# A change to a kernel

A Trainium2 kernel in Tile. Each change is traced through the code before it is run; then its result is given, and at the end why.

## The inputs

From the reference program:

~~~python
D_MODEL = 2048
BATCH = 1
SEQ = 256
DEPTH = 2
N_MIXERS = 4
HEAD_DIM = 128
N_HEADS = D_MODEL // HEAD_DIM
N_KV_HEADS = 4
GROUP = N_HEADS // N_KV_HEADS
INNER = N_HEADS * HEAD_DIM
KV_WIDTH = N_KV_HEADS * HEAD_DIM
IDX_HEADS = 16
IDX_DIM = 64
DSA_TOPK = 256
MOBA_BLOCK = 256
MOBA_TOPK = 3
RET_HEADS = 8
RET_QK_DIM = D_MODEL // RET_HEADS
RET_V_DIM = 2 * RET_QK_DIM
RET_INNER = RET_HEADS * RET_V_DIM
RET_CHUNK = 128
Q_BLOCK = 128
ROPE_THETA = 10000.0
EPS = 1e-6
NEG = -1e30
A_WIDTHS = (INNER, KV_WIDTH, KV_WIDTH, INNER, IDX_HEADS * IDX_DIM, IDX_DIM, IDX_HEADS)
B_WIDTHS = (INNER, KV_WIDTH, KV_WIDTH, INNER)
C_WIDTHS = (RET_HEADS * RET_QK_DIM, RET_HEADS * RET_QK_DIM, RET_INNER, RET_INNER)
D_WIDTHS = (INNER, INNER, INNER, INNER, N_HEADS)
DEPTH_2 = 1
NSA_HEADS = 8
NSA_KV_HEADS = 2
NSA_GROUP = NSA_HEADS // NSA_KV_HEADS
NSA_DIM = NSA_HEADS * HEAD_DIM
NSA_KV_DIM = NSA_KV_HEADS * HEAD_DIM
CMP_BLOCK = 32
CMP_STRIDE = 16
SEL_BLOCK = 64
SEL_TOPK = 16
def setup_inputs(seed=0):
    out = dict(first_inputs(seed))
    for name, value in second_inputs(seed + 1).items():
        if name != "x":
            out[name + "_2"] = value
    return out
def setup_inputs(seed=0):
    import zlib
    import numpy as np
    out = dict(_drawn_inputs(seed))
    spreads = {}
    factors = {'a_norm': 2.769,
     'a_q_norm': 8.0,
     'a_k_norm': 8.0,
     'b_norm': 8.0,
     'b_q_norm': 8.0,
     'b_k_norm': 8.0,
     'norm1_w_2': 17.15,
     'dn_norm_w_2': 60.224,
     'cmp_pe_k_2': 200.0,
     'cmp_pe_v_2': 200.0,
     'norm2_w_2': 31.648,
     'norm_f_w_2': 21.952,
     'cmp_w1_k_2': 14.158,
     'cmp_w2_k_2': 14.779,
     'cmp_w1_v_2': 4.279,
     'cmp_w2_v_2': 3.425}
    for name, (base, spread) in spreads.items():
        noise = np.random.default_rng([zlib.crc32(name.encode()), seed]).standard_normal(out[name].shape)
        drawn = base * np.exp(spread * noise) if base else spread * noise
        out[name] = __import__('jax').numpy.asarray(drawn.astype(out[name].dtype))
    for name, factor in factors.items():
        out[name] = (out[name] * factor).astype(out[name].dtype)
    return out
~~~

## The kernel

This version passes the check below. Parts that the changes do not touch are left out, as marked.

~~~python
import math
from collections import deque
from contextlib import ExitStack
import numpy as np
import concourse.bass as bass
import concourse.tile as tile
from concourse import mybir
from concourse._compat import with_exitstack
F32 = mybir.dt.float32
F32R = mybir.dt.float32r
AF = mybir.ActivationFunctionType
ALU = mybir.AluOpType
AX = mybir.AxisListType
P = 128
T = 256
D = 2048
EPS = 1e-6
NEG = -1e30
SCALE = 128.0 ** -0.5
D_FF = 5632
class Kern:
# ... lines 22 to 27 stand in the diff
        self.credit = {}
        self.later = []
# ... lines 30 to 36 stand in the diff
        self.flip = not self.flip
        b = self.sb.tile([P, 2, 512], F32, tag="hi" if self.flip else "lo", bufs=8, name=name)
        return [b[:, 0], b[:, 1]]
    def small(self, n, name):
        if n <= 8:
            return self.sb.tile([P, n], F32, tag="small", bufs=64, name=name)
        return self.sb.tile([P, n], F32, tag="mid", bufs=6, name=name)
# ... lines 44 to 50 stand in the diff
        self.later.append([n, fn])
    def flush(self, until=lambda: False):
        while self.later and not until():
            self.later.pop(0)[1]()
    def step(self, chain):
# ... lines 56 to 76 left out
    def need(self, name):
        self.flush()
        while name not in self.finished:
            chain = next(c for c in self.bg if any(n == name for n, _ in self.bg[c]))
            self.step(chain)
            self.flush()
    @staticmethod
    def ready(*conds):
        while not all(c() for c in conds):
            yield
    def gemm(self, xT, W, c0, n, evac, ng=4):
# ... lines 88 to 97 stand in the diff
                wl = self.sb.tile([P, 2, n], F32R, tag="wl", bufs=3, name="wl")
                nc.scalar.copy(wh, raw[:, 2 * h:2 * h + 2])
                nc.vector.tensor_tensor(wl, raw[:, 2 * h:2 * h + 2], wh.bitcast(F32), ALU.subtract)
                for c in range(2):
                    kc = 2 * h + c
                    first = g == 0 and kc == 0
                    last = g == ng - 1 and kc == 3
                    for t in range(2):
                        o = pt[t][:, :n]
                        xh = hi[:, kc, t * P:(t + 1) * P]
                        xl = lo[:, kc, t * P:(t + 1) * P]
                        nc.tensor.matmul(o, xh, wh[:, c], start=first, stop=False)
                        nc.tensor.matmul(o, xh, wl[:, c], start=False, stop=False)
                        nc.tensor.matmul(o, xl, wh[:, c], start=False, stop=last)
                    self.tick()
        for t in range(2):
            evac(t, pt[t][:, :n])
    def new_T(self):
        hi = self.sb.tile([P, 4, T], F32R, tag="hi", bufs=8, name="hi")
        lo = self.sb.tile([P, 4, T], F32R, tag="lo", bufs=8, name="lo")
        return hi, lo
    def to_T(self, src, gain=None, scale=None):
        nc = self.nc
        hi, lo = self.new_T()
        for h in range(2):
            tp = self.bank("tp").rearrange("p (c n) -> p c n", c=2)
            for c in range(2):
                for t in range(2):
                    nc.tensor.transpose(tp[:, c, t * P:(t + 1) * P], src(t, 2 * h + c), self.ident)
            if gain is None:
                sl = slice(2 * h, 2 * h + 2)
                if scale is None:
                    nc.scalar.copy(hi[:, sl], tp)
                    nc.vector.tensor_tensor(lo[:, sl], tp, hi[:, sl].bitcast(F32), ALU.subtract)
                else:
                    nc.scalar.activation(hi[:, sl], tp, AF.Copy, scale=scale)
                    nc.vector.scalar_tensor_tensor(lo[:, sl], tp, scale, hi[:, sl].bitcast(F32),
                                                   ALU.mult, ALU.subtract)
            else:
                for c in range(2):
                    k = 2 * h + c
                    g = gain[:, k:k + 1]
                    nc.scalar.activation(hi[:, k], tp[:, c], AF.Copy, scale=g)
                    nc.vector.scalar_tensor_tensor(lo[:, k], tp[:, c], g, hi[:, k].bitcast(F32),
# ... lines 142 to 148 stand in the diff
        v = self.small(n, "rsqv")
        g.tensor_scalar(v, in_, mul, eps, ALU.mult, ALU.add)
        g.tensor_tensor(out, v, self.mhalf[:, :n], ALU.pow)
    def square_sum(self, in_, accum, w=512):
        self.nc.scalar.activation(self.junk()[:, :w], in_, AF.Square, accum_out=accum)
    def norm_rstd(self, ss, dst=None):
        if dst is None:
            dst = [[self.small(1, f"rstd{i}{t}") for t in range(2)] for i in range(3)]
        for t in range(2):
            s = self.small(1, "nsum")
            self.nc.vector.tensor_reduce(s, ss[t], AX.X, ALU.add)
            v = dst[0][t]
            self.rsq(v, s, 1.0 / D, 1)
# ... lines 162 to 164 left out
    def rope4(self, o, x, tC, tS, scal=None, heads=4, hd=128):
# ... lines 166 to 171 left out
        Cb = tC[:, None, :].to_broadcast([P, heads, hd])
        if scal is None:
# ... lines 174 to 176 left out
        for a, b in ((0, half), (half, 0)):
            Sb = tS[:, None, a:a + half].to_broadcast([P, heads, half])
            if scal is None:
# ... lines 180 to 184 left out
    def trans4(self, src, dst, scale=None, n=4, eng=None):
        nc = self.nc
        b = self.bank("tr")
        for h in range(n):
            nc.tensor.transpose(b[:, h * P:(h + 1) * P], src[:, h * P:(h + 1) * P], self.ident)
        if scale is not None:
            nc.scalar.activation(dst, b[:, :n * P], AF.Copy, scale=scale)
        else:
            nc.scalar.copy(dst, b[:, :n * P])
    def setup(self):
        nc, d, sb = self.nc, self.d, self.sb
        self.ident = sb.tile([P, P], F32, name="ident")
        nc.sync.dma_start(self.ident, d["c_ident"])
        self.causal = sb.tile([P, 256], F32, name="causal")
        nc.gpsimd.dma_start(self.causal, d["c_causal"])
        self.mhalf = sb.tile([P, 8], F32, name="mhalf")
# ... lines 201 to 215 stand in the diff
        for i, k in enumerate(("b_norm", "norm1_w_2", "norm2_w_2")):
            nc.gpsimd.dma_start(g1[16 * i:16 * i + 16, :], d[k].rearrange("a (k p) -> (a k) p", p=P))
        def post():
            b = self.bank("gt")
            nc.tensor.transpose(b[:, 0:48], g1[:48, :], self.ident[:48, :48])
            nc.vector.tensor_copy(self.gT[:, 16:64], b[:, 0:48])
        self.defer(16, post)
    def gains2(self):
        nc, d, sb = self.nc, self.d, self.sb
        g1 = self.w2("g1")
        nc.gpsimd.dma_start(g1[:96, :P], d["conv_w_2"].rearrange("a k b (c p) -> (a k b c) p", p=P))
        nc.gpsimd.dma_start(g1[:32, P:2 * P], d["cmp_pe_k_2"][0])
        nc.gpsimd.dma_start(g1[32:64, P:2 * P], d["cmp_pe_v_2"][0])
        nc.gpsimd.dma_start(g1[64:65, P:2 * P], d["dn_norm_w_2"])
        b = self.bank("gt")
        nc.tensor.transpose(b[:, 0:96], g1[:96, :P], self.ident[:96, :96])
        nc.tensor.transpose(b[:, 96:161], g1[:65, P:2 * P], self.ident[:65, :65])
        cols = sb.tile([P, 164], F32, name="cols2")
        nc.vector.tensor_copy(cols[:, :161], b[:, :161])
# ... lines 235 to 251 stand in the diff
        self.nc.gpsimd.dma_start(r, self.d[name])
        return r
    def attn_qprep(self, t, ps, tabs, r, r2, st):
        ssq = self.small(4, "ssq")
        for h in range(4):
            self.square_sum(ps[:, h * P:(h + 1) * P], ssq[:, h:h + 1], P)
        q = self.w2("qr")
        self.rope4(q, ps, tabs[:, 0, t, 0], tabs[:, 0, t, 1])
        sc = self.small(4, f"qsc{t}")
        self.rsq(sc, ssq, r2[t], 4)
        self.nc.gpsimd.tensor_scalar(sc, sc, r[t], SCALE, ALU.mult, ALU.mult)
        qT = self.w2(f"qT{t}")
        def post():
            self.trans4(q, qT)
            st[t] = (qT, sc)
        self.defer(1, post)
# ... lines 268 to 274 left out
    def attn_group(self, st, kT, v, mask, o):
        nc = self.nc
        yield from self.ready(lambda: st[0], lambda: st[1])
        lgs, nbs, pTs = {}, {}, {}
        sms = [self.small(4, "sm") for _ in range(2)]
        def scores(u):
            t, h0, per = u
            qT, sc = st[t]
            S = (t + 1) * P
            lb = self.bank("lg")
            lg = lgs[u] = self.w2("lg")
            for i in range(per):
                h = h0 + i
                nc.tensor.matmul(lb[:, i * S:(i + 1) * S], qT[:, h * P:(h + 1) * P], kT[:, :S],
                                 start=True, stop=True)
            mx, nb = self.small(4, "mx"), self.small(4, "nb")
            for i in range(per):
                nc.vector.tensor_tensor_reduce(
                    lg[:, i * S:(i + 1) * S], lb[:, i * S:(i + 1) * S], mask[t],
# ... lines 294 to 296 left out
        def exps(u):
            t, h0, per = u
            S = (t + 1) * P
            for i in range(per):
                nc.scalar.activation(lgs[u][:, i * S:(i + 1) * S], lgs[u][:, i * S:(i + 1) * S],
                                     AF.Exp, bias=nbs[u][:, i:i + 1],
                                     accum_out=sms[t][:, h0 + i:h0 + i + 1])
        def flip(u):
            t, h0, per = u
            S = (t + 1) * P
            tb = self.bank("pt")
            pT = pTs[u] = self.w2("pT")
            for i in range(per):
                for s in range(t + 1):
                    k = i * (t + 1) + s
                    nc.tensor.transpose(tb[:, k * P:(k + 1) * P],
                                        lgs[u][:, i * S + s * P:i * S + (s + 1) * P], self.ident)
            nc.scalar.copy(pT, tb)
        def values(u):
# ... lines 316 to 326 left out
            rs = self.small(4, "rs")
# ... lines 328 to 330 left out
        yield from self.pipeline(units, [scores, exps, flip, values])
    def kprep(self, t, ps, tabs, r, r2, kTs):
        nc = self.nc
        ssq = self.small(4, "ssk")
        for h in range(4):
            self.square_sum(ps[:, h * P:(h + 1) * P], ssq[:, h:h + 1], P)
        k = self.w2("kr")
        self.rope4(k, ps, tabs[:, 1, t, 0], tabs[:, 1, t, 1])
        sc = self.small(4, "ksc")
        self.rsq(sc, ssq, r2[t], 4)
        nc.gpsimd.tensor_scalar(sc, sc, r[t], None, ALU.mult)
        k3 = k.rearrange("p (h d) -> p h d", h=4)
        nc.vector.tensor_tensor(k3, k3, sc[:, :, None].to_broadcast([P, 4, P]), ALU.mult)
# ... lines 344 to 350 left out
        self.defer(1, post)
    def gate_evac(self, t, ps, rh, o, dst):
        nc = self.nc
        th = self.w2("gth")
        nc.scalar.activation(th, ps, AF.Tanh, scale=rh[t])
        nc.vector.scalar_tensor_tensor(th, th, 1.0, o, ALU.add, ALU.mult)
        nc.vector.scalar_tensor_tensor(dst, ps, rh[t], th, ALU.mult, ALU.mult)
# ... lines 358 to 364 stand in the diff
                self.defer(1, lambda: hT.append(self.x_T(j, gain)))
        return evac
    def attn_layer(self, hT, stats, w_in, w_out, cols, tabs, mask, next_gain):
        nc = self.nc
        r, rh, r2 = stats
# ... lines 370 to 372 left out
        self.gemm(hT, w_in, ck, 512, lambda t, ps: self.kprep(t, ps, tabs, r, r2, kTs))
        self.gemm(hT, w_in, cv, 512,
                  lambda t, ps: nc.scalar.activation(vs[t], ps, AF.Copy, scale=r[t]))
        os = []
        for g in range(4):
            st = [None, None]
            self.gemm(hT, w_in, cq + 512 * g, 512,
                      lambda t, ps: self.attn_qprep(t, ps, tabs, r, r2, st))
            if g == 0 and mask == "dsa":
                mask = self.dsa_mask
            o = [self.w2(f"o{t}") for t in range(2)]
            os.append(o)
            kT = kTs[g // 2][:, (g % 2) * T:(g % 2 + 1) * T]
            self.start(("attn", id(o)), self.attn_group(
                st, kT, lambda s, g=g: vs[s][:, g * P:(g + 1) * P], mask, o))
        oT = []
        for g in range(4):
            o = os[g]
            def evac(t, ps, o=o):
                if t == 0:
                    self.need(("attn", id(o)))
                self.gate_evac(t, ps, rh, o[t], o[t])
                if t == 1:
                    self.defer(2, lambda: oT.append(
                        self.to_T(lambda t, c: o[t][:, c * P:(c + 1) * P])))
            self.gemm(hT, w_in, cg + 512 * g, 512, evac)
        ss = [self.small(4, f"ss{t}") for t in range(2)]
        nT = []
        for j in range(4):
            self.gemm(oT, w_out, 512 * j, 512, self.residual_block(j, next_gain, ss, nT))
        return nT, self.norm_rstd(ss)
    def index_gemm(self, hT, r):
        nc = self.nc
        qi = [[self.w2(f"qi{i}") for i in range(2)] for _ in range(2)]
        misc = [self.sb.tile([P, 80], F32, tag="imisc", bufs=2, name="imisc") for _ in range(2)]
        rope = self.sb.tile([P, 2, 2, 64], F32, tag="rope64", bufs=1, name="rope64")
        nc.gpsimd.dma_start(rope, self.d["c_rope64"])
        for b in range(3):
            def evac(t, ps):
                for dst, lo, hi in ((qi[t][0], 0, 512), (qi[t][1], 512, 1024), (misc[t], 1024, 1104)):
                    a, e = max(lo, b * 368), min(hi, (b + 1) * 368)
                    if a < e:
                        nc.scalar.activation(dst[:, a - lo:e - lo], ps[:, a - b * 368:e - b * 368],
                                             AF.Copy, scale=r[t])
            self.gemm(hT, self.d["a_w_in"][0], 5120 + b * 368, 368, evac)
        self.dsa_mask = []
        self.start("topk", self.topk(qi, misc, rope))
    def topk(self, qi, misc, rope):
        nc = self.nc
        kiT = self.w2("kiT")[:, :T]
        kd = [self.w2(f"kd{t}")[:, :P] for t in range(2)]
        for t in range(2):
            self.rope4(kd[t][:, :64], misc[t][:, :64], rope[:, t, 0], rope[:, t, 1], heads=1, hd=64)
            nc.vector.tensor_copy(kd[t][:, 64:128], kd[t][:, :64])
            nc.vector.tensor_scalar(misc[t][:, 64:80], misc[t][:, 64:80], 0.25, 0.125,
                                    ALU.mult, ALU.mult)
        yield
        for t in range(2):
# ... lines 431 to 437 stand in the diff
        def flip(t, i):
            qT[t, i] = self.w2("qiT")
            self.trans4(qr[t, i], qT[t, i])
        def dots(u):
            t, i, pr = u
            S = (t + 1) * P
            b = [self.bank("ib") for _ in range(2)]
            rels[u] = self.w2("rel")
            for e in range(2):
                nc.tensor.matmul(b[e][:, :S], qT[t, i][64 * e:64 * e + 64, pr * P:(pr + 1) * P],
                                 kiT[64 * e:64 * e + 64, :S], start=True, stop=True)
                nc.scalar.activation(rels[u][:, e * T:e * T + S], b[e][:, :S], AF.Relu)
        def weigh(u):
            t, i, pr = u
            S = (t + 1) * P
            for e in range(2):
                h = 8 * i + 2 * pr + e
                nc.vector.scalar_tensor_tensor(scores[t], rels[u][:, e * T:e * T + S],
                                               misc[t][:, 64 + h:65 + h],
                                               scores[t] if h else self.causal[:, 256 - S:],
# ... lines 458 to 461 left out
        for n, pt in enumerate(parts):
# ... lines 463 to 467 left out
        top = [self.small(8, f"top{t}") for t in range(2)]
        for _ in range(8):
            for t in range(2):
                nc.vector.max(out=top[t], in_=scores[t])
                nc.vector.match_replace(out=scores[t], in_to_replace=top[t], in_values=scores[t],
                                        imm_value=-3.0e38)
# ... lines 474 to 480 stand in the diff
        yield
    def dn_small(self, ab):
        nc, d, sb = self.nc, self.d, self.sb
        v = nc.vector
        row = sb.tile([P, 2, 8], F32, name="dnrow")
        nc.gpsimd.dma_start(row[:, 0], d["a_log_2"].to_broadcast([P, 8]))
        nc.gpsimd.dma_start(row[:, 1], d["dt_bias_2"].to_broadcast([P, 8]))
        tl = lambda n: sb.tile([P, 2, 8], F32, tag="dnsm", bufs=12, name=n)
        a, u, w, e, l = tl("a"), tl("u"), tl("w"), tl("e"), tl("l")
        v.tensor_tensor(a, ab[:, :, 0:8], row[:, 1:2].to_broadcast([P, 2, 8]), ALU.add)
        v.scalar_tensor_tensor(u, a, -1.0, a, ALU.mult, ALU.max)
        nc.scalar.activation(u, u, AF.Exp, scale=-1.0)
# ... lines 493 to 501 left out
        self.g = sb.tile([P, 2, 8], F32, name="dng")
        v.scalar_tensor_tensor(self.g, l, -1.0, row[:, 0:1].to_broadcast([P, 2, 8]), ALU.mult, ALU.mult)
        self.beta, self.betah = sb.tile([P, 2, 8], F32, name="beta"), sb.tile([P, 2, 8], F32, name="betah")
        nc.scalar.activation(self.beta, ab[:, :, 8:16], AF.Tanh, scale=0.5)
# ... lines 506 to 510 left out
        eg = sb.tile([P, 16], F32, name="eg")
# ... lines 512 to 515 left out
    def bc4(self, ap):
        return ap[:, :, None].to_broadcast([P, 4, P])
    def dn_conv(self, kind, g, raw, st):
        nc, v = self.nc, self.nc.vector
        c0 = {"q": 0, "k": 8, "v": 16}[kind] + 4 * g
# ... lines 521 to 523 left out
        def load(hh):
            tp = tps[hh] = self.bank("cvt")
            for c in range(2):
                for t in range(2):
                    nc.tensor.transpose(tp[:, c * T + t * P:c * T + (t + 1) * P],
                                        raw[t][:, (2 * hh + c) * P:(2 * hh + c + 1) * P], self.ident)
        def conv(hh, c):
            ch = c0 + 2 * hh + c
            o, x = ys[hh][:, c * T:(c + 1) * T], tps[hh][:, c * T:(c + 1) * T]
            nc.scalar.activation(o, x, AF.Copy, scale=self.convw[:, 72 + ch:73 + ch])
# ... lines 534 to 568 left out
        for t in range(2):
            b = back(t)
            ss, r = self.small(4, "lss"), self.small(4, "lr")
# ... lines 572 to 577 left out
        if kind == "q":
            qd = self.w2("qd")
            v.tensor_tensor(self.h4(qd), self.h4(n[1]), self.bc4(self.egc[:, hs]), ALU.mult)
            for t in range(2):
                self.trans4(n[t], self.in_pair(st, "qT", t))
                yield
            st["qdT"] = self.w2("qdT")
            self.trans4(qd, st["qdT"])
# ... lines 586 to 588 left out
        for t in range(2):
            v.tensor_tensor(self.h4(kb[t]), self.h4(n[t]), self.bc4(self.beta[:, t, hs]), ALU.mult)
            self.trans4(n[t], self.in_pair(st, "kT", t))
            yield
        for t in range(2):
            self.trans4(kb[t], self.in_pair(st, "kbT", t))
# ... lines 595 to 597 left out
        st["kd"], st["kbg"] = n[0], kb[1]
        yield
    def in_pair(self, st, name, t):
        if t == 0:
            st[name, 0], st[name, 1] = self.pair(name)
        return st[name, t]
# ... lines 604 to 609 left out
    def dn_main(self, g, st, on):
        nc, v = self.nc, self.nc.vector
        hs = slice(4 * g, 4 * g + 4)
        m4 = lambda m: m[:, None, :].to_broadcast([P, 4, m.shape[1]])
# ... lines 614 to 616 left out
        st32 = lambda n: [self.sb.tile([P, 4, 32], F32, tag="st32", bufs=8, name=n) for _ in ts]
# ... lines 618 to 622 left out
        for t in ts:
            b = self.bank("dd")
            for h in range(4):
                nc.tensor.matmul(b[:, h * P:(h + 1) * P], gl[t][:, h * P:(h + 1) * P], self.c_up,
                                 start=True, stop=True)
            nc.scalar.activation(E[t], b, AF.Exp)
# ... lines 629 to 635 stand in the diff
            yield
        for t in ts:
            bq = self.mm4(st["kT", t], st["qT", t], "qk")
            v.tensor_tensor(h4(E[t]), h4(E[t]), m4(self.c_up), ALU.mult)
# ... lines 640 to 642 left out
        for t in ts:
            for b in blocks:
                v.tensor_tensor(Yb[t][b], h4(LT[t])[b, :, b],
                                self.c_m0[b, None, :].to_broadcast([32, 4, 32]), ALU.mult)
# ... lines 647 to 674 left out
        x64 = [self.w2("x64")[:, :T].rearrange("p (h n) -> p h n", h=4) for _ in ts]
        lo64 = slice(0, 64)
        hi64 = slice(64, 128)
        for t in ts:
            b = self.bank("z5")
            for h in range(4):
                for p0 in (0, 64):
                    a, c = slice(p0, p0 + 32), slice(p0 + 32, p0 + 64)
                    nc.tensor.matmul(b[c, h * 32:(h + 1) * 32], h4(LT[t])[a, h, c], X[t][a, h],
                                     start=True, stop=True, tile_position=(p0, p0 + 32))
# ... lines 685 to 691 stand in the diff
                nc.gpsimd.tensor_copy(x64[t][s, :, s], X[t][s])
        yield
        for t in ts:
            b = self.bank("x5")
# ... lines 696 to 703 left out
            for p0 in (0, 64):
                a, c = slice(p0, p0 + 32), slice(p0 + 32, p0 + 64)
                v.tensor_scalar(h4(Y[t])[a, :, c], b[a, :P].rearrange("p (h n) -> p h n", h=4),
                                -1.0, None, ALU.mult)
            v.tensor_scalar(x64[t][32:64, :, 0:32], b[32:64, :P].rearrange("p (h n) -> p h n", h=4),
                            -1.0, None, ALU.mult)
        yield
        z6 = [self.w2("z6")[:, :T].rearrange("p (h n) -> p h n", h=4) for _ in ts]
        for t in ts:
            b = self.bank("z6")
            for h in range(4):
                nc.tensor.matmul(b[hi64, h * 64:(h + 1) * 64], h4(LT[t])[lo64, h, hi64], x64[t][lo64, h],
                                 start=True, stop=True, tile_position=(0, 64))
            nc.scalar.copy(z6[t][hi64].rearrange("p h n -> p (h n)"), b[hi64, :T])
        yield
        for t in ts:
            b = self.bank("x6")
            for h in range(4):
                nc.tensor.matmul(b[lo64, h * 64:(h + 1) * 64], z6[t][hi64, h], h4(Y[t])[hi64, h, hi64],
                                 start=True, stop=True, tile_position=(64, 0))
            v.tensor_scalar(h4(Y[t])[lo64, :, hi64], b[lo64, :T].rearrange("p (h n) -> p h n", h=4),
# ... lines 725 to 727 left out
        for t in ts:
            nc.scalar.copy(u[t], self.mm4(Y[t], st["vb", t], "uu"))
        wT = self.w2("wT")
        nc.scalar.copy(wT, self.mm4(st["kbg"], Y[1], "wT"))
        yield
        S = self.w2("S")
        nc.scalar.copy(S, self.mm4(st["kd"], u[0], "SS"))
        yield
        def outp(t):
            b = self.bank("oo")
            for h in range(4):
                s = slice(h * P, (h + 1) * P)
                if t == 1:
                    nc.tensor.matmul(b[:, s], st["qdT"][:, s], S[:, s], start=True, stop=False)
                nc.tensor.matmul(b[:, s], AT[t][:, s], u[t][:, s], start=t == 0, stop=True)
            ss, r = self.small(4, "oss"), self.small(4, "or")
# ... lines 744 to 753 left out
    def dn_fin(self, g, on, sz, oT):
        v = self.nc.vector
        for t in range(2):
            v.tensor_tensor(on[t], on[t], sz[t][g], ALU.mult)
        yield
        oT[g] = self.to_T(lambda t, c: on[t][:, c * P:(c + 1) * P], gain=self.dnw)
        yield
    def compress(self, kcT, vcT, kc2, VB):
        nc, d, sb, v = self.nc, self.d, self.sb, self.nc.vector
        yield
        blk = {}
        for kind, src in (("k", kcT), ("v", vcT)):
# ... lines 766 to 808 left out
        for kind in "kv":
# ... lines 810 to 813 left out
        xT = self.w2("hxT")[:, :64]
# ... lines 815 to 837 left out
    def nsa_group(self, hk, qT, kT, vs, vw, kc2, VB, gate, oT):
        nc, v = self.nc, self.nc.vector
        yield from self.ready(lambda: qT[0], lambda: qT[1])
        mask = [self.causal[:, 128:], self.causal]
# ... lines 842 to 869 left out
        def scores(u):
            t, h0, per = u
            S = (t + 1) * P
# ... lines 873 to 880 left out
            for k in range(2 * per):
                v.tensor_tensor_reduce(lg[:, k * S:(k + 1) * S], lb[:, k * S:(k + 1) * S], mask[t],
                                       SCALE, -3.0e38, ALU.add, ALU.max, mx[:, k:k + 1])
            nb = nbs[u] = self.small(4, "nnb")
            nc.gpsimd.tensor_scalar(nb[:, :2 * per], mx[:, :2 * per], -1.0, None, ALU.mult)
        def exps(u):
            t, h0, per = u
            S = (t + 1) * P
            sm = sms[u] = self.small(4, "nsm")
            for k in range(2 * per):
                nc.scalar.activation(lgs[u][:, k * S:(k + 1) * S], lgs[u][:, k * S:(k + 1) * S], AF.Exp,
                                     bias=nbs[u][:, k:k + 1], accum_out=sm[:, k:k + 1])
        def probs(u):
            t, h0, per = u
            S = (t + 1) * P
# ... lines 896 to 899 left out
            for k in range(2 * per):
                v.tensor_scalar(lgs[u][:, k * S:(k + 1) * S], lgs[u][:, k * S:(k + 1) * S],
# ... lines 902 to 926 left out
        yield from self.pipeline(units, [scores, exps, probs, flip, values])
        oT[hk] = self.to_T(lambda t, c: o[t][:, c * P:(c + 1) * P])
        yield
    def second(self, hT, stats):
        nc, d, sb, v = self.nc, self.d, self.sb, self.nc.vector
        r, rh, _ = stats
# ... lines 933 to 938 stand in the diff
        self.c_m0, self.c_eye32 = cd[:, 384:416], cd[:, 416:448]
        self.c_lev = cd[:, 448:512].rearrange("p (l n) -> p l n", l=4)
        self.c_hm = cd[:, 512:520]
        self.c_cmask = cd[:, 520:552].rearrange("p (t c) -> p t c", t=2)
        self.c_any = cd[:, 552:554]
        sz = [[self.w2(f"sz{t}{i}") for i in range(2)] for t in range(2)]
        ab = sb.tile([P, 2, 16], F32, name="ab")
        def z_part(t, ps, z0):
            n = ps.shape[1]
            g = z0 // 512
            o = sz[t][g][:, z0 - 512 * g:z0 - 512 * g + n]
            nc.scalar.activation(o, ps, AF.Tanh, scale=rh[t])
            v.scalar_tensor_tensor(o, ps, rh[t], o, ALU.mult, ALU.mult)
            v.scalar_tensor_tensor(o, ps, rh[t], o, ALU.mult, ALU.add)
        def ab_evac(t, ps):
            nc.scalar.activation(ab[:, t], ps[:, 248:264], AF.Copy, scale=r[t])
# ... lines 955 to 959 left out
        vs, vw = ([b[:, :T], b[:, T:]] for b in (self.w2("vs"), self.w2("vw")))
        gate = [sb.tile([P, 24], F32, name=f"nsag{t}") for t in range(2)]
        def kpart(t, ps, dsts):
            k = self.w2("k2")[:, :T]
            self.rope4(k, ps, rope[:, t, 0], rope[:, t, 1], scal=r[t], heads=2)
            self.defer(1, lambda: self.tr2(k, dsts, t))
        def evac_c(t, ps):
            kpart(t, ps[:, :T], [kcT[:, h * T:(h + 1) * T] for h in range(2)])
            vv = self.w2("vcr")[:, :T]
            nc.scalar.activation(vv, ps[:, T:], AF.Copy, scale=r[t])
            self.defer(1, lambda: self.tr2(vv, [vcT[:, h * T:(h + 1) * T] for h in range(2)], t))
        def evac_s(t, ps):
            kpart(t, ps[:, :T], [kTs[h][:, 0:T] for h in range(2)])
            nc.scalar.activation(vs[t], ps[:, T:], AF.Copy, scale=r[t])
        def evac_w1(t, ps):
            kpart(t, ps[:, :T], [kTs[h][:, T:2 * T] for h in range(2)])
            nc.scalar.activation(vw[t][:, 0:12], ps[:, T:T + 12], AF.Copy, scale=r[t])
        def evac_w2(t, ps):
            nc.scalar.activation(vw[t][:, 12:T], ps[:, 0:244], AF.Copy, scale=r[t])
            nc.scalar.activation(gate[t], ps[:, 244:268], AF.Tanh, scale=rh[t])
            v.tensor_scalar(gate[t], gate[t], 1.0, 0.5, ALU.add, ALU.mult)
        self.gemm(hT, W, 1024, 512, evac_c)
        kc2 = sb.tile([P, 2, 16], F32, name="kc2")
        VB = [self.w2(f"VB{h}") for h in range(2)]
        self.start("cmp", self.compress(kcT, vcT, kc2, VB), "n")
        self.gemm(hT, W, 1536, 512, evac_s)
        self.gemm(hT, W, 2048, 268, evac_w1)
        self.gemm(hT, W, 2316, 268, evac_w2)
        nT = [None, None]
        for hk in range(2):
            qT = [None, None]
            def evac_q(t, ps, qT=qT):
                q, dst = self.w2("q2"), self.w2(f"q2T{t}")
                self.rope4(q, ps, rope[:, t, 0], rope[:, t, 1], scal=r[t])
# ... lines 994 to 996 left out
                self.defer(1, post)
            self.gemm(hT, W, 512 * hk, 512, evac_q)
            self.start(("nsa", hk), self.nsa_group(hk, qT, kTs[hk], vs, vw, kc2, VB, gate, nT), "n")
        self.gemm(hT, W, 6432, 264, ab_evac)
        st = [{}, {}]
        on = []
        for g in range(2):
            for i, kind in enumerate("qkv"):
# ... lines 1005 to 1018 stand in the diff
        for j in range(4):
            m = [self.ev(f"md{t}") for t in range(2)]
            md.append(m)
            self.gemm(hT, W, 6696 + 512 * j, 512,
# ... lines 1023 to 1045 stand in the diff
        for j in range(4):
            self.gemm(mT, d["w_o_2"][0], 512 * j, 512, self.residual_block(j, self.gT[:, 48:64], ss, h2))
        return h2, self.norm_rstd(ss)
    def tr2(self, src, dsts, t):
        nc = self.nc
        b = self.bank("tr2")
        for h in range(2):
            nc.tensor.transpose(b[:, h * P:(h + 1) * P], src[:, h * P:(h + 1) * P], self.ident)
        for h in range(2):
            nc.scalar.copy(dsts[h][:, t * P:(t + 1) * P], b[:, h * P:(h + 1) * P])
    def ffn(self, h2, stats):
        nc, d, v = self.nc, self.d, self.nc.vector
        r, _, _ = stats
        gb = [self.w2(f"gf{j}") for j in range(4)]
        for j in range(4):
            nc.gpsimd.dma_start(gb[j], d["norm_f_w_2"][512 * j:512 * j + 512].unsqueeze(0).to_broadcast([P, 512]))
        ss = [self.small(4, f"ss{t}") for t in range(2)]
        for p0, p1 in ((0, 4), (4, 8), (8, 11)):
            aT = []
            for jb in range(p0, p1):
                s = [self.w2(f"sg{t}") for t in range(2)]
                self.gemm(h2, d["w_ffn_gate_2"][0], 512 * jb, 512,
                          lambda t, ps: nc.scalar.activation(s[t], ps, AF.Silu, scale=r[t]))
                def evac(t, ps, s=s):
                    v.scalar_tensor_tensor(s[t], ps, r[t], s[t], ALU.mult, ALU.mult)
                    if t == 1:
# ... lines 1072 to 1123 stand in the diff
        if self.stop == "A":
            return self.dump_x()
        tabs = self.tables(rope, "b_q_norm", "b_k_norm")
        hT, stats = self.attn_layer(hT, stats, d["b_w_in"][0], d["b_w_out"][0],
                                    (0, 2048, 2560, 3072), tabs,
                                    [self.causal[:, 128:], self.causal], self.gT[:, 32:48])
        if self.stop == "B":
            return self.dump_x()
        h2, stats = self.second(hT, stats)
# ... lines 1133 to 1135 left out
_INS = ['x', 'a_norm', 'a_w_in', 'a_q_norm', 'a_k_norm', 'a_w_out', 'b_norm', 'b_w_in', 'b_q_norm',
# ... lines 1137 to 1140 left out
def constants():
# ... lines 1142 to 1147 left out
    def rope(inv, d):
        ang = (np.arange(T, dtype=np.float32)[:, None] * inv[None, :]).astype(np.float64)
# ... lines 1150 to 1154 left out
    c["c_ropeA"] = rope(inv(128), 128)
    c["c_rope64"] = rope(inv(64), 64)
    c["c_rope2"] = rope(np.float32(1) / (10000.0 ** (np.arange(0, 128, 2) / 128)).astype(np.float32), 128)
# ... lines 1158 to 1165 left out
    for lv in range(1, 5):
# ... lines 1167 to 1169 left out
        lev.append(((i % 32) // (2 * w) == col[None, :] // (2 * w)) & (i % (2 * w) >= w))
# ... lines 1171 to 1175 left out
    for t in range(2):
        ok = (cend[None, :] <= (t * P + q)[:, None]) & (np.arange(16) < 15)[None, :]
        cm.append(np.where(ok, 0.0, NEG))
        anyv.append(ok.any(1, keepdims=True))
# ... lines 1180 to 1183 left out
def tile_forward(ctx: ExitStack, tc: tile.TileContext, d, out, stop=None):
    Kern(ctx, tc, d, out, stop).run()
def kernel(**inputs):
# ... lines 1187 to 1190 left out
    given.update(constants())
    arrays, d = {}, {}
    for name, a in given.items():
        arrays[f"in_{name}_dram"] = a
        d[name] = nc.dram_tensor(f"in_{name}_dram", a.shape, mybir.dt.from_np(a.dtype),
                                 kind="ExternalInput").ap()
    out = nc.dram_tensor("out_0_dram", (1, T, D), F32, kind="ExternalOutput").ap()
    with tile.TileContext(nc) as tc:
        tile_forward(tc, d, out)
    r = _run(nc, [arrays], core_ids=[0])
    return r.results[0]["out_0_dram"]
~~~

## The check

Each version is built for the chip and then run in the instruction-level simulator with its race detector on. The run must end, and the outputs must be finite and agree with the reference within bounds. A version can fail by a data race, a semaphore race, a deadlock, NaN or inf, wrong values, a read of memory that it has not written, or a refusal by the build. The simulator fills memory that was never written with NaN and refuses most reads of bytes that still belong to an earlier tile. Tile gives a tile its slot at its first write; tiles of one tag take their slots in the order in which the code first writes them, while other ready work may be reordered; a deadlock over slots is found when the kernel is built.

## Change 1, to the kernel above

~~~diff
--- before.py
+++ after.py
@@ -22,6 +22,8 @@
     def __init__(self, ctx, tc, d, out, stop=None):
         self.tc, self.nc, self.d, self.out, self.stop = tc, tc.nc, d, out, stop
         self.sb = ctx.enter_context(tc.tile_pool(name="sb", bufs=1))
+        self.dr = ctx.enter_context(tc.tile_pool(name="dr", bufs=1, space=bass.MemoryType.DRAM))
+        self.parked = self.dr.tile([T, D], F32, name="parked")
         self.ps = ctx.enter_context(tc.tile_pool(name="ps", bufs=1, space=bass.MemoryType.PSUM))
         self.bg = {}
         self.rate = {}
@@ -30,7 +32,7 @@
         self.flip = False
         self.finished = set()
     def w2(self, name, dt=F32):
-        return self.sb.tile([P, 512], dt, tag="w2", bufs=19, name=name)
+        return self.sb.tile([P, 512], dt, tag="w2", bufs=29, name=name)
     def ev(self, name):
         return self.sb.tile([P, 512], F32, tag="ev", bufs=8, name=name)
     def pair(self, name):
@@ -44,7 +46,7 @@
     def bank(self, name):
         return self.ps.tile([P, 512], F32, tag="at", bufs=4, name=name)
     def junk(self):
-        return self.sb.tile([P, 512], F32, tag="junk", bufs=1, name="junk")
+        return self.sb.tile([P, 512], mybir.dt.bfloat16, tag="junk", bufs=1, name="junk")
     def start(self, name, gen, chain="a"):
         self.bg.setdefault(chain, deque()).append((name, gen))
     def defer(self, n, fn):
@@ -88,10 +90,10 @@
         nc = self.nc
         pt = [self.ps.tile([P, 512], F32, tag="mm", bufs=4, name="mm") for _ in range(2)]
         for g in range(ng):
+            self.flush(lambda: len(xT) > g and xT[g] is not None)
             raw = self.sb.tile([P, 4, n], F32, tag="raw", bufs=3, name="raw")
             nc.sync.dma_start(
                 raw, W[g * 512:(g + 1) * 512, c0:c0 + n].rearrange("(c p) n -> p c n", p=P))
-            self.flush(lambda: len(xT) > g and xT[g] is not None)
             hi, lo = xT[g]
             for h in range(2):
                 wh = self.sb.tile([P, 2, n], F32R, tag="wh", bufs=3, name="wh")
@@ -142,7 +144,7 @@
                                                    ALU.mult, ALU.subtract)
         return hi, lo
     def x_T(self, j, gain):
-        return self.to_T(lambda t, c: self.x[t][:, (4 * j + c) * P:(4 * j + c + 1) * P],
+        return self.to_T(lambda t, c: self.x[t][j][:, c * P:(c + 1) * P],
                          gain=gain[:, 4 * j:4 * j + 4])
     def rsq(self, out, in_, mul, n, eps=EPS):
         g = self.nc.gpsimd
@@ -201,15 +203,23 @@
         nc.vector.memset(self.mhalf, -0.5)
         self.gT = sb.tile([P, 64], F32, name="gT")
         g1 = self.w2("g1")[:, :P]
-        nc.scalar.dma_start(g1[:16, :], d["a_norm"].rearrange("a (k p) -> (a k) p", p=P))
-        self.x = [sb.tile([P, D], F32, name=f"x{t}") for t in range(2)]
-        for j in range(4):
-            for t in range(2):
-                nc.scalar.dma_start(self.x[t][:, j * 512:(j + 1) * 512],
-                                    d["x"][0, t * P:(t + 1) * P, j * 512:(j + 1) * 512])
+        nc.sync.dma_start(g1[:16, :], d["a_norm"].rearrange("a (k p) -> (a k) p", p=P))
+        self.x = [[self.w2(f"x{t}{j}") for j in range(4)] for t in range(2)]
         b = self.bank("gt")
         nc.tensor.transpose(b[:, 0:16], g1[:16, :], self.ident[:16, :16])
         nc.vector.tensor_copy(self.gT[:, 0:16], b[:, 0:16])
+    def load_x(self, j, src):
+        for t in range(2):
+            self.nc.sync.dma_start(self.x[t][j], src[t * P:(t + 1) * P, j * 512:(j + 1) * 512])
+    def park_x(self):
+        for j in range(4):
+            for t in range(2):
+                self.nc.gpsimd.dma_start(self.parked[t * P:(t + 1) * P, j * 512:(j + 1) * 512],
+                                         self.x[t][j])
+    def fetch_x(self):
+        self.x = [[self.w2(f"x{t}{j}") for j in range(4)] for t in range(2)]
+        for j in range(4):
+            self.load_x(j, self.parked)
     def gains(self):
         nc, d = self.nc, self.d
         g1 = self.w2("g1")[:, :P]
@@ -235,17 +245,22 @@
         for i in range(161, 164):
             nc.vector.tensor_copy(cols[:, i:i + 1], cols[:, 160:161])
         self.convw, self.peT, self.dnw = cols[:, :96], cols[:, 96:160], cols[:, 160:164]
-    def tables(self, rope, qn, kn):
+    def tables(self, rope, qn, kn, wait=0):
         nc, sb = self.nc, self.sb
         tabs = sb.tile([P, 2, 2, 2, P], F32, tag="tabs", bufs=1, name="tabs")
-        for i, nm in enumerate((qn, kn)):
-            gb = self.w2("gb")[:, :P]
-            nc.gpsimd.dma_start(gb, self.d[nm].to_broadcast([P, P]))
-            for t in range(2):
-                nc.vector.tensor_tensor(tabs[:, i, t, 0], rope[:, t, 0], gb, ALU.mult)
-                for a, b in ((0, 64), (64, 0)):
-                    nc.vector.tensor_tensor(tabs[:, i, t, 1, a:a + 64], rope[:, t, 1, a:a + 64],
-                                            gb[:, b:b + 64], ALU.mult)
+        gb = []
+        for nm in (qn, kn):
+            g = self.w2("gb")[:, :P]
+            nc.gpsimd.dma_start(g, self.d[nm].to_broadcast([P, P]))
+            gb.append(g)
+        def fill():
+            for i in range(2):
+                for t in range(2):
+                    nc.vector.tensor_tensor(tabs[:, i, t, 0], rope[:, t, 0], gb[i], ALU.mult)
+                    for a, b in ((0, 64), (64, 0)):
+                        nc.vector.tensor_tensor(tabs[:, i, t, 1, a:a + 64], rope[:, t, 1, a:a + 64],
+                                                gb[i][:, b:b + 64], ALU.mult)
+        self.defer(wait, fill)
         return tabs
     def load_rope(self, name):
         r = self.sb.tile([P, 2, 2, P], F32, tag="rope", bufs=1, name="rope")
@@ -358,7 +373,7 @@
     def residual_block(self, j, gain, ss, hT, last=False):
         nc = self.nc
         def evac(t, ps):
-            xb = self.x[t][:, j * 512:(j + 1) * 512]
+            xb = self.x[t][j]
             nc.vector.tensor_tensor(xb, ps, xb, ALU.add)
             self.square_sum(xb, ss[t][:, j:j + 1])
             if t == 1:
@@ -431,7 +446,7 @@
             self.trans4(kd[t], kiT[:, t * P:(t + 1) * P], n=1)
         qr, qT, rels, scores = {}, {}, {}, []
         for t in range(2):
-            scores.append(self.sb.tile([P, 256], F32, tag="score", bufs=2, name="score")[:, :(t + 1) * P])
+            scores.append(self.w2("score")[:, :(t + 1) * P])
         def turn(t, i):
             qr[t, i] = self.w2("qir")
             self.rope4(qr[t, i], qi[t][i], rope[:, t, 0], rope[:, t, 1], heads=8, hd=64)
@@ -474,7 +489,7 @@
                 yield
         for t in range(2):
             S = (t + 1) * P
-            mask = self.sb.tile([P, 256], F32, tag=f"dmask{t}", bufs=1, name="dmask")[:, :S]
+            mask = self.w2("dmask")[:, :S]
             nc.vector.tensor_scalar(mask, scores[t], -2.0e38, NEG, ALU.is_gt, ALU.mult)
             nc.vector.tensor_tensor(mask, mask, self.causal[:, 256 - S:], ALU.add)
             self.dsa_mask.append(mask)
@@ -629,7 +644,7 @@
             yield
         LT, AT, Y = [[self.w2(n) for _ in ts] for n in ("LT", "AT", "Y")]
         for t in ts:
-            nc.gpsimd.memset(Y[t], 0.0)
+            v.memset(Y[t], 0.0)
             bk = self.mm4(st["kT", t], st["kbT", t], "kk")
             v.tensor_tensor(h4(LT[t]), h4(E[t]), m4(self.c_strict), ALU.mult)
             v.tensor_tensor(LT[t], LT[t], bk, ALU.mult)
@@ -685,7 +700,7 @@
             for p0 in (32, 96):
                 c = slice(p0, p0 + 32)
                 nc.scalar.copy(z[t][c].rearrange("p h n -> p (h n)"), b[c, :P])
-            nc.gpsimd.memset(x64[t][lo64], 0.0)
+            v.memset(x64[t][lo64], 0.0)
             for s in blocks:
                 nc.gpsimd.tensor_copy(h4(Y[t])[s, :, s], Yb[t][s])
             for s in blocks[:2]:
@@ -933,6 +948,7 @@
         W = d["w_in_2"][0]
         rope = self.load_rope("c_rope2")
         self.gains2()
+        self.defer(24, self.park_x)
         cd = sb.tile([P, 128 * 4 + 8 + 32 + 2], F32, tag="tabs", bufs=1, name="dnc")
         nc.gpsimd.dma_start(cd, d["c_dn"])
         self.c_up, self.c_lst, self.c_strict = (cd[:, i * P:(i + 1) * P] for i in range(3))
@@ -1005,14 +1021,14 @@
                 raw = [self.ev(f"raw{t}") for t in range(2)]
                 self.gemm(hT, W, 2584 + 1024 * i + 512 * g, 512,
                           lambda t, ps: nc.scalar.activation(raw[t], ps, AF.Copy, scale=r[t]))
-                self.start((kind, g), self.dn_conv(kind, g, raw, st[g]), "d")
+                self.start((kind, g), self.dn_conv(kind, g, raw, st[g]), "de"[g])
             on.append([self.w2(f"on{t}") for t in range(2)])
-            self.start(("dn", g), self.dn_main(g, st[g], on[g]), "d")
+            self.start(("dn", g), self.dn_main(g, st[g], on[g]), "de"[g])
         self.gemm(hT, W, 5656, 512, lambda t, ps: z_part(t, ps, 0))
         self.gemm(hT, W, 6168, 264, lambda t, ps: z_part(t, ps, 512))
         dT = [None, None]
         for g in range(2):
-            self.start(("fin", g), self.dn_fin(g, on[g], sz, dT), "d")
+            self.start(("fin", g), self.dn_fin(g, on[g], sz, dT), "de"[g])
         for hk in range(2):
             self.need(("nsa", hk))
         md = []
@@ -1023,23 +1039,21 @@
                       lambda t, ps: nc.scalar.activation(m[t], ps, AF.Tanh, scale=rh[t]))
             self.gemm(nT, d["w_up_nsa_2"][0], 512 * j, 512,
                       lambda t, ps: v.scalar_tensor_tensor(m[t], m[t], 1.0, ps, ALU.add, ALU.mult), ng=2)
-        mt = []
-        for j in range(4):
-            m = [self.w2(f"mn{t}") for t in range(2)]
-            mt.append(m)
-            self.gemm(hT, W, 6696 + 2048 + 512 * j, 512,
-                      lambda t, ps: nc.scalar.activation(m[t], ps, AF.Tanh, scale=rh[t]))
         for g in range(2):
             self.need(("fin", g))
         mT = []
         for j in range(4):
-            m = mt[j]
+            m = [self.w2(f"mn{t}") for t in range(2)]
+            self.gemm(hT, W, 6696 + 2048 + 512 * j, 512,
+                      lambda t, ps: nc.scalar.activation(m[t], ps, AF.Tanh, scale=rh[t]))
             def evac(t, ps, m=m, j=j):
                 v.scalar_tensor_tensor(m[t], m[t], 1.0, ps, ALU.add, ALU.mult)
                 v.tensor_tensor(m[t], m[t], md[j][t], ALU.add)
                 if t == 1:
                     self.defer(2, lambda: mT.append(
                         self.to_T(lambda t, c: m[t][:, c * P:(c + 1) * P], scale=0.5)))
+            if j == 0:
+                self.fetch_x()
             self.gemm(dT, d["w_up_dn_2"][0], 512 * j, 512, evac, ng=2)
         ss = [self.small(4, f"ss{t}") for t in range(2)]
         h2 = []
@@ -1072,52 +1086,57 @@
                         self.defer(2, lambda: aT.append(
                             self.to_T(lambda t, c: s[t][:, c * P:(c + 1) * P])))
                 self.gemm(h2, d["w_ffn_up_2"][0], 512 * jb, 512, evac)
+            tail = p1 == 11
             for j in range(4):
-                def evac(t, ps):
-                    xb = self.x[t][:, j * 512:(j + 1) * 512]
+                def evac(t, ps, j=j):
+                    xb = self.x[t][j]
                     v.tensor_tensor(xb, ps, xb, ALU.add)
-                    if p1 == 11:
+                    if tail:
                         self.square_sum(xb, ss[t][:, j:j + 1])
                         if j < 3:
                             v.tensor_tensor(xb, xb, gb[j], ALU.mult)
                 self.gemm(aT, d["w_ffn_down_2"][0, p0 * 512:p1 * 512], 512 * j, 512, evac, ng=p1 - p0)
-        r = [self.small(1, f"rf{t}") for t in range(2)]
         for t in range(2):
-            s = self.small(1, "nsum")
+            s, r = self.small(1, "nsum"), self.small(1, "rf")
             v.tensor_reduce(s, ss[t], AX.X, ALU.add)
-            self.rsq(r[t], s, 1.0 / D, 1)
-        for j in (3, 2, 1, 0):
-            for t in range(2):
-                xb = self.x[t][:, j * 512:(j + 1) * 512]
+            self.rsq(r, s, 1.0 / D, 1)
+            q = nc.sync if t == 0 else nc.scalar
+            for j in (3, 2, 1, 0):
+                xb = self.x[t][j]
                 if j == 3:
-                    v.scalar_tensor_tensor(xb, xb, r[t], gb[j], ALU.mult, ALU.mult)
+                    v.scalar_tensor_tensor(xb, xb, r, gb[j], ALU.mult, ALU.mult)
                 elif j == 2:
-                    v.tensor_scalar(xb, xb, r[t], None, ALU.mult)
+                    v.tensor_scalar(xb, xb, r, None, ALU.mult)
                 else:
-                    nc.scalar.activation(xb, xb, AF.Copy, scale=r[t])
-                q = nc.sync if t == 0 else nc.gpsimd
-                q.dma_start(self.out[0, t * P:(t + 1) * P, j * 512:(j + 1) * 512], xb)
+                    nc.scalar.activation(xb, xb, AF.Copy, scale=r)
+                nc.sync.dma_start(self.out[0, t * P:(t + 1) * P, j * 512:(j + 1) * 512], xb)
     def dump_x(self):
         for t in range(2):
-            self.nc.sync.dma_start(self.out[0, t * P:(t + 1) * P, :], self.x[t])
+            for j in range(4):
+                self.nc.sync.dma_start(self.out[0, t * P:(t + 1) * P, j * 512:(j + 1) * 512],
+                                       self.x[t][j])
     def run(self):
         nc, d = self.nc, self.d
         self.setup()
         ss = [self.small(4, f"ss{t}") for t in range(2)]
-        hT = [self.x_T(0, self.gT)]
+        hT = []
+        def first(j):
+            self.load_x(j, d["x"][0])
+            hT.append(self.x_T(j, self.gT))
+        first(0)
         for j in range(1, 4):
-            self.defer(4 * j - 2, lambda j=j: hT.append(self.x_T(j, self.gT)))
+            self.defer(0, lambda j=j: first(j))
         stats = [self.small(1, f"st{i}") for i in range(6)]
         stats = (stats[0:2], stats[2:4], stats[4:6])
         def norm():
             for j in range(4):
                 for t in range(2):
-                    self.square_sum(self.x[t][:, j * 512:(j + 1) * 512], ss[t][:, j:j + 1])
+                    self.square_sum(self.x[t][j], ss[t][:, j:j + 1])
             self.norm_rstd(ss, stats)
-        self.defer(13, norm)
+        self.defer(18, norm)
         self.gains()
         rope = self.load_rope("c_ropeA")
-        tabs = self.tables(rope, "a_q_norm", "a_k_norm")
+        tabs = self.tables(rope, "a_q_norm", "a_k_norm", 28)
         self.index_gemm(hT, stats[0])
         hT, stats = self.attn_layer(hT, stats, d["a_w_in"][0], d["a_w_out"][0],
                                     (0, 2048, 2560, 3072), tabs, "dsa", self.gT[:, 16:32])
~~~

### Trace

1. Hunks in diff order.
   - `__init__`: a DRAM pool `dr` with tile `parked` [256, 2048] F32.
   - `w2`: 19 to 29 buffers. `junk`: bf16 instead of F32.
   - `gemm`: the `flush` for `xT[g]` moves ahead of the `raw` load.
   - `x_T`, `residual_block`, `ffn`, `dump_x`: `self.x[t]` becomes `self.x[t][j]`, eight `w2` tiles.
   - `setup`: no x load; `load_x`, `park_x`, `fetch_x` are new.
   - `tables`: multiplies deferred by `wait`.
   - `topk`: `score` and `dmask` move to tag `w2`.
   - `dn_main`: two memsets move from GpSimd to VectorE.
   - `second`: `park_x` deferred by 24; group 1 of the delta part goes on chain "e"; the `mn` gemms move into the loop that builds `mT`; `fetch_x` at j == 0.
   - `ffn` tail: per-t `r`, output DMAs on sync.
   - `run`: `first(j)` loads and transposes; `norm` deferred by 18 instead of 13; `tables(..., 28)`.

2. Space per partition. `w2` gains 10 × 2048 = 20480 B. Removed: x 2 × 8192 = 16384, score 2 × 1024 = 2048, dmask 2 × 1024 = 2048, junk 1024; total 21504. Net is −1024 B, so SBUF does not grow past the passing version.

3. Operand legality. `v.memset(Y[t], 0.0)` and `v.memset(x64[t][lo64], 0.0)` are SBUF writes from VectorE, and partitions 0..63 are a plain dim-0 slice. `junk` as bf16 is an SBUF output of a ScalarE `Square`; the value used is `accum_out`, an F32 `small` tile. The Trainium skill says ScalarE computes in FP32 and accumulates the fp32 results, so a bf16 discard output leaves the sum alone. Both close.

4. Names of x. `self.x` is built in `setup` by `self.w2(f"x{t}{j}")` and first written in `load_x`. `first(0)` runs `load_x(0, ...)` before `x_T(0, ...)`, and each later `first(j)` does likewise. Do all eight pieces exist before `norm`? The three `first(j)` entries stand ahead of `norm` in `self.later`, and group 3 of the first gemm forces `len(xT) > 3`. So the x data is written before `norm` reads it.

5. Does `norm` itself come early enough for its readers? Writers of the stats: `self.norm_rstd(ss, stats)` inside `norm`, where `v = dst[0][t]` is written by `self.rsq(v, s, 1.0 / D, 1)`. First reader: `self.index_gemm(hT, stats[0])`, whose evac does `nc.scalar.activation(dst[...], ps[...], AF.Copy, scale=r[t])`.
   - Ticks per gemm: `self.tick()` stands in the `for c in range(2)` loop, inside `for h in range(2)`, inside `for g in range(ng)`. With ng=4 that is 4 × 2 × 2 = 16.
   - The evac follows immediately: `for t in range(2): evac(t, pt[t][:, :n])`, after tick 16 of the first gemm.
   - `defer` is `self.later.append([n, fn])`, without scaling of n.

6. The body of `tick` is left out, so its rate must be inferred from the passing numbers. Those were `4 * j - 2` = 2, 6, 10 for `x_T(1..3)`, needed by groups 1, 2, 3 at ticks 4, 8, 12, and 13 for `norm`, needed at 16. All fit a countdown of one per tick for every entry. Could a countdown of the head entry only be meant? Then the old `norm` would begin its 13 only once `x_T(3)` had gone, which the flush at g=3 forces no later than tick 12. Waits of 2, then 6, then a forced pop at 12, would put it at tick 25, after the evac at 16, and the passing version would read unwritten stats. So a head-only countdown is excluded.

7. With one per tick, the new `norm` is due only after tick 18. Trip by trip:
   - before the first gemm: `hT` holds one element and `later` holds first(1), first(2), first(3), norm(18), the gains post(16), the tables fill(28).
   - g=0: flush returns at once; first(1..3) go by ticks or by the flushes at g=1, 2, 3. Those flushes stop at `len(xT) > g`, at most after first(3), so they never pop `norm`.
   - tick 16: `norm` still has 2 left, and the evac of block b=0 is emitted with `scale=r[t]`.
   - after tick 18, in the second gemm (b=1): `norm` is emitted.

8. Can anything else emit `norm` before the first evac? `need` flushes everything, but no `need` occurs before or inside `index_gemm`. `setup`, `gains`, `load_rope` and `tables` call neither `flush` nor `tick` in the printed lines, and `topk` starts only after the three gemms. The evac does not flush. So `stats[0][0]` and `stats[0][1]` are read in program order before any write. Tile orders accesses by the traced program order; a write traced later cannot become the producer of an earlier read. The stats are fresh `small` tiles, with no earlier data under that name. This is a read of never-written bytes, subject to the inferred tick rate.

9. Remaining places. `tables` with 28: the first reader is `kprep`, after 3 × 16 + 16 = 64 ticks, so `fill` precedes it. `gb` lives two tiles longer, early on.

10. Slots of `w2` in the first layer: x 8, dmask 2, kTs 2 and vs 2 (creation left out), `os` 8 give 22 of 29, leaving 7. Previously the same without x and dmask was 12 of 19, leaving 7. During topk the pool holds x 8 and score 2 within the 10 new slots; the brief overlap with dmask takes two more, at a time when `qir`, `qiT` and `rel` are draining. No cycle is shown.

11. `park_x` at 24 ticks in `second` reads x before the next writer; `fetch_x` makes new tiles and reads `parked` long after, and Tile orders the DRAM tile's accesses. Residual blocks follow `fetch_x`. The ffn tail writes `r` per t before its readers.

12. Chain "e" lets groups 0 and 1 of `dn_main` interleave; both draw on tags such as `st32`. `step`, `tick` and the rates are left out, so a slot cycle cannot be shown or excluded.

13. Ranking: the unwritten `stats[0]` read by the first `index_gemm` evac is met on every schedule, since it is fixed in program order (18 against 16 ticks). Slot trouble from chain "e" is only possible. The forecast is a read of memory that was never written.

Verdict before the run: it reads memory that it has not written, or goes out of bounds (chance of passing: 17 in 100).

### Result

The version read memory that it had not written, or went out of bounds.

~~~text
RuntimeError: Attempt to read data for sbuf tensor st0_108 (id: 23) accessed memory that's uninitialized
~~~

## Trying a fix

Step 7 of the trace found this fault: `st0_108` in the message is the tile `st0`, that is `stats[0]`, which `norm` writes after tick 18, later than the evacuation after tick 16 reads it. A repair has to bring `norm` below 16; 13 is the passing version's count.

~~~diff
--- before.py
+++ after.py
@@ -1134,5 +1134,5 @@
                     self.square_sum(self.x[t][j], ss[t][:, j:j + 1])
             self.norm_rstd(ss, stats)
-        self.defer(18, norm)
+        self.defer(13, norm)
         self.gains()
         rope = self.load_rope("c_ropeA")
~~~

At 13 ticks `norm` is emitted before the first gemm's evacuations, and behind the three `first(j)` entries, so both the x pieces and the stats are written before their readers. No tile and no byte is added. The failing version was built and reached the simulator, so its slots had no deadlock, and this move hardly alters them. The risk left is a fault further on that the early stop hid: the interleaved chains "d" and "e", or the parked x. Chance of passing: 82 in 100.

The patched version passed the check.

The run confirms that `self.defer(13, norm)` cures the fault in the simulator; the patched version was not run on a chip. It gives up the five ticks' later start of `norm`. "`stats[0]`" is the pair `st0`, `st1`; the message's tile is `stats[0][0]`. The tick counts rest on the left-out body of `tick`. Chain "e" and the parked x were not tested alone.

## Why change 1 failed

The deciding rule is the checker's, seen in the message: an activation may not read its `scale` operand, here `r[t]`, from an SBUF tile that nothing has written. Tile cannot make a write traced later the producer of an earlier read. Before the change, `self.defer(13, norm)` protected these lines. A chip would be harmed too: by the traced order, the code scales the first 368 columns of the index projection by whatever bytes the tile holds.

The trace in hindsight. The forecast was right. Step 7 decided it, with step 5's count of 16 ticks and step 8's absence of any other flush. The body of `tick` is left out, so step 6 inferred its rate from the delays of the passing kernel; the message and the passing run with 13 in place of 18 fit it.

Step 10 adds up but rests on lines that are left out. Its sums hold only if kTs and vs are `w2` tiles, and their creation is not printed.

Step 12 left chain "e" open. The patched version keeps that chain, and its build met no deadlock over slots.

To carry over. When a deferred write is given a larger delay, count the ticks up to the first traced reader of its result, and check whether any flush on the way forces that write out.
